# A change to a kernel

A Trainium2 kernel in Tile for eight cores. Each change is traced through the code before it is run; then its result is given, and at the end why.

## The inputs

From the reference program:

~~~python
D_MODEL = 1024
BATCH = 1
SEQ = 256
DEPTH = 2
HEAD_DIM = 64
NSA_HEADS = 12
NSA_KV_HEADS = 4
NSA_GROUP = NSA_HEADS // NSA_KV_HEADS
NSA_WIDTH = NSA_HEADS * HEAD_DIM
NSA_KV_WIDTH = NSA_KV_HEADS * HEAD_DIM
N_BRANCH = 3
CMP_LEN = 32
CMP_STRIDE = 16
CMP_HIDDEN = 4 * HEAD_DIM
SEL_BLOCK = 64
SEL_TOP = 16
WINDOW = 512
Q_BLOCK = 128
GMLP_CHUNK = 128
GMLP_GROUPS = 12
GMLP_WIDTH = 3 * D_MODEL // 4
GMLP_GROUP_DIM = GMLP_WIDTH // GMLP_GROUPS
MEM_LEN = 256
MEM_HEADS = 4
MEM_WIDTH = MEM_HEADS * HEAD_DIM
D_FF = -(-8 * D_MODEL // (3 * 256)) * 256
ROPE_THETA = 10000.0
NORM_EPS = 1e-6
NEG_INF = -1e30
FORCE_BONUS = 1e4
NSA_IN = NSA_WIDTH + 6 * NSA_KV_WIDTH + N_BRANCH * NSA_HEADS + MEM_WIDTH
GMLP_IN = 2 * GMLP_WIDTH + MEM_WIDTH
kernel_name = 'hybrid_gmlp_nsa_interleaved'
_first_inputs = setup_float32
~~~

The reference program's inputs, by name, type and shape, before any split over the cores:

~~~text
x: bfloat16 [1, 256, 1024]
mem: bfloat16 [1, 256, 1024]
norm_mix: bfloat16 [2, 1024]
norm_ffn: bfloat16 [2, 1024]
norm_mem: bfloat16 [2, 1024]
norm_final: bfloat16 [1024]
w_mem_kv: bfloat16 [2, 1024, 512]
ffn_w_gate: bfloat16 [2, 1024, 2816]
ffn_w_up: bfloat16 [2, 1024, 2816]
ffn_w_down: bfloat16 [2, 2816, 1024]
gmlp_w_in: bfloat16 [1, 1024, 1792]
gmlp_v_norm: bfloat16 [1, 768]
gmlp_w_s: bfloat16 [1, 12, 128, 128]
gmlp_b_s: bfloat16 [1, 12, 128]
gmlp_w_out: bfloat16 [1, 1024, 1024]
nsa_w_in: bfloat16 [1, 1024, 2596]
nsa_pe_k: bfloat16 [1, 32, 64]
nsa_pe_v: bfloat16 [1, 32, 64]
nsa_ck_w1: bfloat16 [1, 2048, 256]
nsa_ck_w2: bfloat16 [1, 256, 64]
nsa_cv_w1: bfloat16 [1, 2048, 256]
nsa_cv_w2: bfloat16 [1, 256, 64]
nsa_w_out: bfloat16 [1, 1024, 1024]
~~~

## The kernel

This version passes the check below.

~~~python
import numpy as np
import ml_dtypes
import concourse.bass as bass
from concourse import mybir
BF = mybir.dt.bfloat16
F32 = mybir.dt.float32
A = mybir.AluOpType
ACT = mybir.ActivationFunctionType
AX = mybir.AxisListType.X
G8 = [list(range(8))]
ALL = ("core_a", "core_b", "hbm")
EPS = 1e-6
def input_shard_spec():
    return {
        "ffn_w_gate": (None, None, ALL),
        "ffn_w_up": (None, None, ALL),
        "ffn_w_down": (None, None, ALL),
        "gmlp_w_out": (None, None, ALL),
        "nsa_w_out": (None, None, ALL),
    }
def _tables():
    bf = ml_dtypes.bfloat16
    t = {}
    t["ident"] = np.eye(128, dtype=np.float32).astype(bf)
    s = np.arange(128)
    t["tril"] = (0.5 * (s[:, None] <= s[None, :])).astype(np.float32).astype(bf)
    tok = np.arange(256)
    key = np.arange(256)
    m = np.where(key[None, :] <= tok[:, None], 0.0, -1e30).astype(np.float32)
    m = m.reshape(2, 128, 256)
    t["mask"] = np.stack([m, m.reshape(2, 128, 2, 128).transpose(0, 3, 2, 1).reshape(2, 128, 256)], 2).astype(bf)
    t["half"] = (0.5 * (np.arange(192)[None, :] // 64 == np.arange(3)[:, None])).astype(np.float32).astype(bf)
    ce = np.arange(15) * 16 + 31
    okc = ce[None, :] <= tok[:, None]
    mc = np.where(okc, 0.0, -1e30).astype(np.float32)
    t["maskc"] = np.concatenate([mc, np.zeros((256, 1), np.float32)], 1).reshape(2, 128, 16).astype(bf)
    t["valid"] = okc.any(-1).astype(np.float32).reshape(2, 128, 1)
    half = 32
    inv = (10000.0 ** (-np.arange(half, dtype=np.float32) / half)).astype(np.float32)
    ang = tok[:, None].astype(np.float32) * inv[None, :]
    co, si = np.cos(ang), np.sin(ang)
    cs = np.concatenate([co, co, -si, si], 1).astype(np.float32)
    t["cs"] = cs.reshape(2, 128, 128)
    return t
def kernel(tc, ins, outs):
    nc = tc.nc
    out = outs[0]
    with (
        tc.sbuf_pool(name="sb", bufs=1) as sb,
        tc.tile_pool(name="pp", bufs=7, space=bass.MemoryType.PSUM) as pp,
        tc.tile_pool(name="pw", bufs=1, space=bass.MemoryType.PSUM) as pw,
        nc.allow_non_contiguous_dma("weight slices"),
    ):
        with tc.manual_schedule():
            _body(tc, nc, ins, out, sb, pp, pw)
def _body(tc, nc, ins, out, sb, pp, pw):
    F = {"svA": 1}
    for n in ("E1", "E2", "E4", "E5", "E6", "y"):
        F.update({n + "0": 128, n + "1": 128})
    F.update({"E2s": 2, "E4s": 2, "E6s": 2, "ys0": 1, "ys1": 1, "hk": 32, "hv": 32})
    F.update({f"a{l}{t}": 256 for l in range(2) for t in range(3)})
    tile = lambda n, f: sb.tile([96 if n in ("a02", "a12") else 128, 8, f], F32 if f < 128 else BF, name="ex_" + n)
    bufs = {n: tile(n, f) for n, f in F.items() if n[:2] != "E4" or f < 128}
    e4 = sb.tile([128, 2, 8, 128], BF, name="ex_E4")
    shared = [b[:] for b in bufs.values()] + [e4[:]]
    bufs.update({"E4": e4, "E40": e4[:, 0], "E41": e4[:, 1]})
    with tc.collective(replica_groups=G8, shared_outs=shared, sems=len(bufs)) as cc:
        sems = dict(zip(bufs, cc.sems))
        def send(name, src):
            return cc.remote_dma_broadcast_einops(bufs[name][:], src, remote_sem=sems[name], repeat="R p f -> S p R f")
        def recv(name, inc):
            return cc.wait_inc(sems[name], inc, acquire=[bufs[name][:]])
        _run(tc, nc, ins, out, sb, pp, pw, bufs, send, recv)
def _run(tc, nc, ins, out, sb, pp, pw, bufs, send, recv):
    tab = {k: nc.inline_tensor(v, name="tb_" + k) for k, v in _tables().items()}
    SYNC = mybir.DependencyInfo(mybir.DependencyClass.Sync, mybir.DependencyReason.DATA)
    def T(name, shape, dt=BF, tag=None):
        return sb.tile(shape, dt, name=name, **({"tag": tag} if tag else {}))
    def ps(name, dt=F32, shape=None):
        if shape is None:
            shape = [128, 512] if dt == F32 else [128, 1024]
        return pp.tile(shape, dt, name=name, tag="ps")
    def after(i, gate):
        tc.add_manual_dep(i.ins, gate.ins.name, SYNC, reason="order")
        return i
    def dma(dst, src, gate=None, eng=None):
        i = (eng or nc.sync).dma_start(out=dst, in_=src)
        if gate is not None:
            after(i, gate)
        return i
    def mm(o, l, r, start, stop):
        return nc.tensor.matmul(o, lhsT=l, rhs=r, start=start, stop=stop)
    kp = lambda ap: ap.rearrange("(k p) n -> p k n", p=128)
    def bc(ap, n):
        return ap.unsqueeze(2).to_broadcast([ap.shape[0], ap.shape[1], n])
    wsrc = T("wsrc", [128, 128])
    nc.vector.memset(wsrc[:], 0.5)
    pdum = pw.tile([128, 512], F32, name="pdum")
    def warm(n):
        for _ in range(n):
            mm(pdum[:].rearrange("p (a n) -> p a n", a=4), wsrc[:], wsrc[:].unsqueeze(1).to_broadcast([128, 4, 128]), True, True)
    x, mem = ins["x"], ins["mem"]
    wi, wn, wkvm = ins["gmlp_w_in"], ins["nsa_w_in"], ins["w_mem_kv"]
    ident = T("ident", [128, 128])
    nmix = T("nmix", [16, 128])
    vecs = T("vecs", [32, 128])
    bsr = T("bsr", [3, 128])
    half = T("half", [3, 192])
    memn_ = T("memn_", [128, 2, 1024])
    rows = lambda n: ins[n].rearrange("l (k p) -> (l k) p", p=128)
    dma(memn_[:, 0, :], mem[0, 0:128], eng=nc.scalar)
    dma(nmix[:], rows("norm_mix"), eng=nc.scalar)
    dma(ident[:], tab["ident"][:, :], eng=nc.scalar)
    nc.scalar.preload_act_table(ACT.Gelu_apprx_tanh)
    pid = nc.partition_id()
    c = pid // 4
    j = pid % 4
    xn = T("xn", [128, 1024])
    dma(xn[:], x[0, bass.ds(c * 128, 128), :])
    wv_t = T("wv_t", [128, 8, 256])
    dma(wv_t[:], kp(wi[0])[:, :, bass.ds(j * 192 + 768, 256)])
    dma(memn_[:, 1, :], mem[0, 128:256])
    dma(vecs[0:16, :], rows("norm_mem"))
    dma(vecs[16:32, :], rows("norm_ffn"))
    dma(bsr[:], ins["gmlp_b_s"][0, bass.ds(j * 3, 3)])
    dma(half[:], tab["half"][:, :])
    wmq = T("wmq", [128, 8, 64])
    dma(wmq[:], kp(wi[0])[:, :, bass.ds(j * 64 + 1536, 64)])
    wkvl = [T(f"wkvl{l}", [128, 8, 2, 64]) for l in range(2)]
    def load_kvm(l, i, gate=None):
        dma(wkvl[l][:, :, i, :], kp(wkvm[l])[:, :, bass.ds(j * 64 + 256 * i, 64)], gate)
    load_kvm(0, 0)
    load_kvm(0, 1)
    wu_t = T("wu_t", [128, 8, 256])
    dma(wu_t[:], kp(wi[0])[:, :, bass.ds(j * 192, 256)])
    def load_wout(name, w, gate=None):
        t = T(name, [128, 4, 256])
        dma(t[0:96], w[0, 0:768].rearrange("(j p h) n -> p j (h n)", j=4, h=2), gate)
        dma(t[96:128], w[0, 768:1024].rearrange("(j p h) n -> p j (h n)", j=4, h=2), gate)
        return t
    def load_ffn_up(l, gates):
        g = T(f"wg{l}", [128, 8, 352], tag="wg")
        u = T(f"wup{l}", [128, 8, 352], tag="wup")
        dma(g[:], kp(ins["ffn_w_gate"][l]), gates[0])
        for h in range(2):
            dma(u[:, 4 * h:4 * h + 4], kp(ins["ffn_w_up"][l])[:, 4 * h:4 * h + 4], gates[1 + h])
        return g, u
    def load_ffn_down(l, gate=None):
        a = T(f"wda{l}", [128, 8, 256], tag="wda")
        b = T(f"wdb{l}", [96, 8, 128], tag="wdb")
        v = ins["ffn_w_down"][l].rearrange("(r q) n -> r q n", r=8)
        dma(a[:], v[:, 0:256, :].rearrange("r (p h) n -> p r (h n)", h=2), gate)
        dma(b[:], v[:, 256:352, :].rearrange("r p n -> p r n"), gate)
        return a, b
    ones_b = T("ones_b", [128, 1])
    nc.gpsimd.memset(ones_b[:], 1.0 / 1024)
    mhalf = T("mhalf", [128, 8], F32)
    nc.gpsimd.memset(mhalf[:], -0.5)
    kvn = [T(f"kvn{l}", [128, 2, 129]) for l in range(2)]
    vo = T("vo", [128, 2, 2, 65])
    for l in range(2):
        nc.gpsimd.memset(kvn[l][:, :, 128:129], 1.0)
    nc.gpsimd.memset(vo[:, :, :, 64:65], 1.0)
    ones_r = T("ones_r", [1, 128])
    nc.gpsimd.memset(ones_r[:], 1.0)
    kT = T("kT", [128, 2, 256])
    for b in range(2):
        nc.gpsimd.memset(kT[64 - 64 * b:128 - 64 * b, b, :], 0.0)
    junk = T("junk", [128, 1024])
    junk2 = T("junk2", [128, 1024])
    def rsqrt(name, ms, n, eps=EPS):
        if eps:
            me = T(name + "_e", [128, n], F32)
            nc.vector.tensor_scalar(me[:], ms, eps, None, op0=A.add)
            ms = me[:]
        r = T(name, [128, n], F32)
        nc.gpsimd.tensor_tensor(r[:], ms, mhalf[:, 0:n], op=A.pow)
        return r
    pvec = ps("pvec", BF)
    warm(5)
    nc.tensor.transpose(pvec[:, 0:16], nmix[:], ident[0:16, 0:16])
    warm(3)
    vT = T("vT", [128, 48], F32)
    nc.vector.tensor_copy(vT[:, 0:16], pvec[:, 0:16])
    msm = T("msm", [128, 2], F32)
    nc.vector.scalar_tensor_tensor(junk2[:], memn_[:, 0, :], 1.0 / 1024, memn_[:, 0, :], op0=A.mult, op1=A.mult,
                                   accum_out=msm[:, 0:1])
    msx = T("msx", [128, 1], F32)
    nc.scalar.activation(junk[:], xn[:], ACT.Square, scale=1.0 / 32, accum_out=msx[:])
    xTs = [T("xTa", [128, 5, 128]), T("xTb", [128, 3, 128])]
    xT = lambda k: xTs[k // 5][:, k % 5, :]
    pxt = [ps("pxta", BF), ps("pxtb", BF)]
    for k in range(8):
        o = (k % 5) * 128
        nc.tensor.transpose(pxt[k // 5][:, o:o + 128], xn[:, k * 128:(k + 1) * 128], ident[:])
    for a, b in ((0, 3), (3, 5)):
        nc.vector.tensor_tensor(xTs[0][:, a:b, :], pxt[0][:, a * 128:b * 128].rearrange("p (k n) -> p k n", k=b - a),
                                bc(vT[:, a:b], 128), op=A.mult)
    for k in (5, 6, 7):
        nc.scalar.activation(xT(k), pxt[1][:, (k - 5) * 128:(k - 4) * 128], ACT.Copy, scale=vT[:, k:k + 1])
    rsx = rsqrt("rsx", msx[:], 1)
    pmt = [ps(f"pmt0_{q}", BF) for q in range(3)]
    slot = lambda k: (0, k) if k < 4 else (1 + (k - 4) // 2, k % 2)
    def mem_transposes(pmt, t):
        for k in range(8):
            q, i = slot(k)
            o = i * 256 + t * 128
            nc.tensor.transpose(pmt[q][:, o:o + 128], memn_[:, t, k * 128:(k + 1) * 128], ident[:])
    mem_transposes(pmt, 0)
    pv = ps("pv")
    for k in range(8):
        mm(pv[:, 0:192], xT(k), wv_t[:, k, 0:192], k == 0, k == 7)
    v = T("v", [128, 192], F32)
    nc.scalar.activation(v[:], pv[:, 0:192], ACT.Gelu_apprx_tanh, scale=rsx[:, 0:1])
    sv = T("sv", [128, 1], F32)
    sv_i = nc.scalar.activation(junk[:, 0:192], v[:], ACT.Square, scale=768 ** -0.5, accum_out=sv[:])
    gv = T("gv", [1, 192])
    dma(gv[:], ins["gmlp_v_norm"][0:1, bass.ds(j * 192, 192)], sv_i)
    ws = T("ws", [128, 3, 128])
    dma(ws[:], ins["gmlp_w_s"][0, bass.ds(j * 3, 3)].rearrange("g t s -> t g s"), sv_i)
    tril = T("tril", [128, 128])
    dma(tril[:], tab["tril"][:, :], sv_i)
    xr = T("xr", [128, 2, 128])
    dma(xr[:], x[0, :, bass.ds(pid * 128, 128)].rearrange("(t p) n -> p t n", p=128), sv_i)
    wo0 = load_wout("wo0", ins["gmlp_w_out"], sv_i)
    pvec2 = ps("pvec2", BF)
    nc.tensor.transpose(pvec2[:, 0:32], vecs[:], ident[0:32, 0:32])
    nc.vector.tensor_copy(vT[:, 16:48], pvec2[:, 0:32])
    rsc0 = T("rsc0", [128, 1], F32)
    nc.vector.tensor_scalar(rsc0[:], rsx[:], 0.125, None, op0=A.mult)
    mem_transposes(pmt, 1)
    def mem_evac(l, pmt, n, eng):
        memT = [T(f"memT{l}_{q}", [128, (4, 2, 2)[q], 256], tag=f"memT{q}") for q in range(3)]
        for k in range(8):
            q, i = slot(k)
            src = pmt[q][:, i * 256:(i + 1) * 256]
            g = vT[:, 16 + 8 * l + k:17 + 8 * l + k]
            if k >= n and eng is nc.scalar:
                nc.scalar.activation(memT[q][:, i, :], src, ACT.Copy, scale=g)
            else:
                (eng if k >= n else nc.vector).tensor_scalar(memT[q][:, i, :], src, g, None, op0=A.mult)
        return memT
    memT0 = mem_evac(0, pmt, 6, nc.scalar)
    nc.scalar.activation(junk[:], memn_[:, 1, :], ACT.Square, scale=1.0 / 32, accum_out=msm[:, 1:2])
    nc.scalar.preload_act_table(ACT.Exp)
    svA = bufs["svA"]
    inc0 = send("svA", sv[:])
    rsm = rsqrt("rsm", msm[:], 2)
    w0 = recv("svA", inc0)
    ffn0_g = T("wg0", [128, 8, 352], tag="wg")
    ffn0_u = T("wup0", [128, 8, 352], tag="wup")
    dma(ffn0_g[:], kp(ins["ffn_w_gate"][0]), w0)
    dma(ffn0_u[:, 0:4], kp(ins["ffn_w_up"][0])[:, 0:4], w0)
    wkv = T("wkv", [128, 8, 6, 64])
    def load_wkv(slots, gate):
        for i in slots:
            off = (1280, 1792, 768, 1024, 1536, 2048)[i]
            dma(wkv[:, :, i, :], kp(wn[0])[:, :, bass.ds(j * 64 + off, 64)], gate)
    load_wkv((1,), w0)
    identf = T("identf", [128, 128], F32)
    nc.gpsimd.tensor_copy(identf[:], ident[:])
    kmT = [T(f"kmT{l}", [64, 256]) for l in range(2)]
    qmT = [T(f"qmT{l}", [64, 128]) for l in range(2)]
    pmq = ps("pmq")
    for k in range(8):
        mm(pmq[:, 0:64], xT(k), wmq[:, k, :], k == 0, k == 7)
    pgv = ps("pgv")
    qmr0 = T("qmr0", [128, 64])
    nc.vector.tensor_scalar(qmr0[:], pmq[:, 0:64], rsc0[:, 0:1], None, op0=A.mult)
    pqm0 = ps("pqm0", BF)
    warm(4)
    def mem_kv(l, memT, rsm, between):
        for t in range(2):
            pkvm = ps(f"pkvm{l}_{t}")
            for k in range(8):
                mm(pkvm[:, 0:128], memT[slot(k)[0]][:, slot(k)[1], t * 128:(t + 1) * 128],
                   wkvl[l][:, k].rearrange("p i n -> p (i n)"), k == 0, k == 7)
            nc.vector.tensor_scalar(kvn[l][:, t, 0:128], pkvm[:, 0:128], rsm[:, t:t + 1], None, op0=A.mult)
            if t == 0:
                between()
    def mem_kT(l):
        pkt = ps(f"pkmT{l}", BF)
        for t in range(2):
            nc.tensor.transpose(pkt[0:64, t * 128:(t + 1) * 128], kvn[l][:, t, 0:64], ident[:])
        nc.scalar.copy(kmT[l][:], pkt[0:64, 0:256])
    def queries0():
        nc.tensor.transpose(pqm0[0:64, 0:128], qmr0[:], ident[:])
        nc.vector.tensor_copy(qmT[0][:], pqm0[0:64, 0:128])
    mem_kv(0, memT0, rsm, queries0)
    pu = ps("pu")
    def u_product(k0, k1):
        for k in range(k0, k1):
            mm(pu[:, 0:192], xT(k), wu_t[:, k, 0:192], k == 0, k == 7)
    mm(pgv[:, 0:192], ones_r[:], gv[:], True, True)
    u_product(0, 6)
    mem_kT(0)
    u_product(6, 8)
    vg = T("vg", [128, 192], F32)
    nc.vector.tensor_tensor(vg[:], v[:], pgv[:, 0:192], op=A.mult)
    sv1 = T("sv1", [128, 1], F32)
    nc.vector.tensor_reduce(sv1[:], svA[:, bass.ds(c * 4, 4), 0], axis=AX, op=A.add)
    rsv = rsqrt("rsv", sv1[:], 1)
    class MemAttention:
        def __init__(self, l):
            self.l = l
        def scores(self):
            l = self.l
            self.sc = ps(f"msc{l}")
            mm(self.sc[:, 0:256], qmT[l][:], kmT[l][:], True, True)
            for t in range(2):
                mm(self.sc[:, 256 + t * 128:384 + t * 128], kmT[l][:, t * 128:(t + 1) * 128], qmT[l][:], t == 0, False)
        def max(self):
            self.nm = T(f"mnm{self.l}", [128, 1])
            nc.vector.reduce_max(self.nm[:], self.sc[:, 0:256], axis=AX, negate=True)
        def sub(self):
            mm(self.sc[:, 256:512].rearrange("p (t n) -> p t n", t=2), self.nm[:, 0:1].to_broadcast([128, 128]),
               ident[:].unsqueeze(1).to_broadcast([128, 2, 128]), False, True)
        def exp(self):
            self.pT = T(f"mpT{self.l}", [128, 256])
            nc.scalar.activation(self.pT[:], self.sc[:, 256:512], ACT.Exp)
        def values(self):
            l = self.l
            self.po = ps(f"mpo{l}")
            for t in range(2):
                mm(self.po[:, 0:65], self.pT[:, t * 128:(t + 1) * 128], kvn[l][:, t, 64:129], t == 0, t == 1)
        def recip(self):
            self.rc = T(f"mrc{self.l}", [128, 1], F32)
            nc.vector.reciprocal(self.rc[:], self.po[:, 64:65])
        def out(self, mo):
            nc.scalar.activation(mo[:, 192:256], self.po[:, 0:64], ACT.Copy, scale=self.rc[:, 0:1])
    ma0 = MemAttention(0)
    ma0.scores()
    pws = ps("pws", BF)
    for g in range(3):
        nc.tensor.transpose(pws[:, g * 128:(g + 1) * 128], ws[:, g, :], ident[:])
    z = T("z", [128, 192], F32)
    z2 = T("z2", [128, 192], F32)
    nc.vector.tensor_scalar(z[:], pu[:, 0:192], rsx[:, 0:1], None, op0=A.mult)
    nc.scalar.activation(z2[:], z[:], ACT.Square)
    ma0.max()
    ma0.sub()
    px1 = [ps(f"px1_{t}") for t in range(2)]
    for t in range(2):
        mm(px1[t][:, 0:128], xr[:, t, :], ident[:], True, False)
    nc.vector.scalar_tensor_tensor(z2[:], z2[:], 1.0 / 0.044715, z[:], op0=A.add, op1=A.mult)
    tu = T("tu", [128, 192], F32)
    nc.scalar.activation(tu[:], z2[:], ACT.Tanh, scale=0.044715 * 0.7978845608028654)
    vn = T("vn", [128, 192])
    nc.vector.tensor_scalar(vn[:], vg[:], rsv[:, 0:1], None, op0=A.mult)
    wsT = T("wsT", [128, 3, 128])
    nc.vector.tensor_tensor(wsT[:], pws[:, 0:384].rearrange("p (g n) -> p g n", g=3),
                            tril[:].unsqueeze(1).to_broadcast([128, 3, 128]), op=A.mult)
    ma0.exp()
    pmx = ps("pmx")
    mm(pmx[:, 0:192], bsr[:], half[:], True, False)
    warm(2)
    for g in range(3):
        mm(pmx[:, g * 64:(g + 1) * 64], wsT[:, g, :], vn[:, g * 64:(g + 1) * 64], False, g == 2)
    ma0.values()
    warm(3)
    u = T("u", [128, 192], F32)
    nc.vector.scalar_tensor_tensor(u[:], tu[:], 1.0, z[:], op0=A.add, op1=A.mult)
    mo0 = T("mo0", [128, 256])
    ma0.recip()
    ma0.out(mo0)
    nc.vector.tensor_tensor(mo0[:, 0:192], pmx[:, 0:192], u[:], op=A.mult)
    def gather_features(name, mo, n_warm):
        pt = [ps(f"{name}_pt{h}", BF) for h in range(2)]
        mov = mo[:].rearrange("p (f h) -> p h f", h=2)
        for h in range(2):
            nc.tensor.transpose(pt[h][:, 0:128], mov[:, h, :], ident[:])
        warm(n_warm)
        mine = [T(f"{name}_m{h}", [128, 128]) for h in range(2)]
        incs = []
        for h in range(2):
            m_i = nc.vector.tensor_copy(mine[h][:], pt[h][:, 0:128])
            incs.append(send(f"{name}{h}", mine[h][:]))
        for h in range(2):
            recv(f"{name}{h}", incs[h])
        return [bufs[f"{name}{h}"] for h in range(2)], m_i
    def out_proj(po, every, wo):
        for h in range(2):
            ev = every[h][:].rearrange("p (c j) t -> p j c t", c=2)
            for t in range(2):
                for jj in range(4):
                    mm(po[t][:, 0:128], wo[:, jj, h * 128:(h + 1) * 128], ev[:, jj, t], False, jj == 3 and h == 1)
    def send_x(name, px, gain, x_, n_warm):
        sq = T(f"{name}_sq", [128, 256])
        xg = [T(f"{name}_xg{t}", [128, 128]) for t in range(2)]
        st = T(f"{name}_st", [128, 2], F32)
        pst = ps(f"{name}_ps")
        hv = lambda t: slice(t * 128, (t + 1) * 128)
        nc.vector.tensor_scalar(xg[0][:], px[0][:, 0:128], gain, None, op0=A.mult)
        inc0 = send(name + "0", xg[0][:])
        nc.scalar.activation(sq[:, hv(1)], px[1][:, 0:128], ACT.Square)
        nc.scalar.activation(sq[:, hv(0)], px[0][:, 0:128], ACT.Square)
        for t in (1, 0):
            mm(pst[:, t:t + 1], sq[:, hv(t)], ones_b[:], True, True)
        nc.vector.tensor_scalar(xg[1][:], px[1][:, 0:128], gain, None, op0=A.mult)
        st_i = nc.vector.tensor_scalar(st[:], pst[:, 0:2], EPS / 8, None, op0=A.add)
        incs = send(name + "s", st[:])
        inc1 = send(name + "1", xg[1][:])
        for t in range(2):
            nc.scalar.copy(x_[:, hv(t)], px[t][:, 0:128])
        warm(n_warm)
        recv(name + "0", inc0)
        recv(name + "s", incs)
        recv(name + "1", inc1)
        return [bufs[name + "0"], bufs[name + "1"]], st_i
    def norms(name):
        ss = T(f"{name}_ss", [128, 2], F32)
        nc.vector.tensor_reduce(ss[:], bufs[name + "s"][:].rearrange("p r t -> p t r"), axis=AX, op=A.add)
        return rsqrt(f"{name}_rs", ss[:], 2, 0)
    def ffn_act(l, every, rs, wg, wu, loads=None):
        rb = T(f"rb{l}", [128, 256], F32)
        rows_ = (128, 128, 96)
        cols = (slice(0, 256, 2), slice(1, 256, 2), slice(256, 352))
        pg, pu_, incs = {}, {}, {}
        s1 = [T(f"s1_{l}_{t}", [128, 256], F32, tag=f"s1_{t}") for t in range(3)]
        s2 = [T(f"s2_{l}_{t}", [128, 256], F32, tag=f"s2_{t}") for t in range(3)]
        def product(p, w, t, tiles=(0, 1)):
            for tt in tiles:
                for k in range(8):
                    mm(p[0:rows_[t], tt * 128:(tt + 1) * 128], w[:, k, cols[t]], every[tt][:, k, :], k == 0, k == 7)
        def gate(t):
            m = rows_[t]
            nc.vector.tensor_tensor(s1[t][0:m], pg[t][0:m, 0:256], rb[0:m], op=A.mult)
            nc.scalar.activation(s1[t][0:m], s1[t][0:m], ACT.Silu)
        def up(t):
            m = rows_[t]
            nc.vector.tensor_tensor(s2[t][0:m], pu_[t][0:m, 0:256], rb[0:m], op=A.mult)
        def scale(t):
            m = rows_[t]
            nc.vector.tensor_tensor(s1[t][0:m], s1[t][0:m], rb[0:m], op=A.mult)
        def finish(t):
            m = rows_[t]
            mine = T(f"act_m{l}_{t}", [m, 256])
            m_i = nc.vector.tensor_tensor(mine[:], pu_[t][0:m, 0:256] if t == 2 else s2[t][0:m], s1[t][0:m], op=A.mult)
            if loads is not None:
                loads(t, m_i)
            incs[t] = send(f"a{l}{t}", mine[:])
        def banks(t):
            pg[t], pu_[t] = ps(f"pg{l}_{t}"), ps(f"pu{l}_{t}")
            if t == 2:
                pg[3] = ps(f"pg{l}_3")
        banks(0)
        pr = ps(f"prs{l}")
        product(pg[0], wg, 0, (0,))
        product(pu_[0], wu, 0, (0,))
        product(pg[0], wg, 0, (1,))
        for tt in range(2):
            mm(pr[:, tt * 128:(tt + 1) * 128], rs[:, tt:tt + 1].to_broadcast([128, 128]), identf[:], True, True)
        nc.scalar.copy(rb[:], pr[:, 0:256])
        product(pu_[0], wu, 0, (1,))
        banks(1)
        product(pg[1], wg, 1)
        product(pu_[1], wu, 1)
        for t in range(2):
            gate(t)
            up(t)
            finish(t)
            if t == 0:
                banks(2)
                for tt in range(2):
                    product(pg[2 + tt], wg, 2, (tt,))
                product(pu_[2], wu, 2)
        m = rows_[2]
        for tt in range(2):
            o = slice(tt * 128, (tt + 1) * 128)
            nc.vector.tensor_tensor(s1[2][0:m, o], pg[2 + tt][0:m, o], rb[0:m, o], op=A.mult)
            nc.scalar.activation(s1[2][0:m, o], s1[2][0:m, o], ACT.Silu)
        scale(2)
        finish(2)
        for t in range(3):
            recv(f"a{l}{t}", incs[t])
        return [bufs[f"a{l}{t}"] for t in range(3)]
    nc.scalar.preload_act_table(ACT.Silu)
    e1, m1 = gather_features("E1", mo0, 5)
    dma(ffn0_u[:, 4:8], kp(ins["ffn_w_up"][0])[:, 4:8], m1)
    load_wkv((0,), m1)
    gcol = T("gcol", [128, 5], F32)
    nc.vector.tensor_copy(gcol[:].unsqueeze(2), vT[:, 0:48].rearrange("p (a k) -> p a k", k=8)[:, 1:6, bass.ds(pid, 1)])
    g_ffn0, g_mix1, g_ffn1 = gcol[:, 3:4], gcol[:, 0:1], gcol[:, 4:5]
    out_proj(px1, e1, wo0)
    x1 = T("x1", [128, 256], F32)
    pmt1 = [ps(f"pmt1_{q}", BF) for q in range(3)]
    e2, st2 = send_x("E2", px1, g_ffn0, x1, 0)
    mem_transposes(pmt1, 0)
    mem_transposes(pmt1, 1)
    px2 = [ps(f"px2_{t}") for t in range(2)]
    for t in range(2):
        mm(px2[t][:, 0:128], identf[:], x1[:, t * 128:(t + 1) * 128], True, False)
    rs2 = norms("E2")
    memT1 = mem_evac(1, pmt1, 4, nc.scalar)
    ffd0 = load_ffn_down(0, st2)
    wq = T("wq", [128, 8, 256])
    cs = T("cs", [128, 2, 128], F32)
    pe = T("pe", [8, 2, 128])
    w2 = T("w2", [128, 2, 2, 64])
    mask = T("mask", [128, 2, 256])
    maskc = T("maskc", [128, 16])
    valid = T("valid", [128, 1], F32)
    for l in range(2):
        load_kvm(1, l, st2)
    dma(cs[:], tab["cs"].rearrange("t p n -> p t n"), st2)
    for i, n in enumerate(("k", "v")):
        dma(pe[:, i, :], ins[f"nsa_pe_{n}"][0].rearrange("(m l) d -> m (l d)", l=2)[bass.ds(c * 8, 8)], st2)
        dma(w2[:, i], kp(ins[f"nsa_c{n}_w2"][0]), st2)
    def loads0(t, gate):
        if t == 2:
            dma(wq[:], kp(wn[0])[:, :, bass.ds(j * 192, 256)], gate)
    a0 = ffn_act(0, e2, rs2, ffn0_g, ffn0_u, loads0)
    nc.scalar.preload_act_table(ACT.Exp)
    def down_T(po, evs, t, wda, wdb):
        for tt in range(2):
            for r in range(8):
                l = wda[:, r, t * 128:(t + 1) * 128] if t < 2 else wdb[:, r, :]
                mm(po[tt][:, 0:128], l, evs[t][:, r, tt * 128:(tt + 1) * 128], False, t == 2 and r == 7)
    for t in range(3):
        down_T(px2, a0, t, *ffd0)
    x2 = T("x2", [128, 256], F32)
    e4, st4 = send_x("E4", px2, g_mix1, x2, 0)
    w2f = T("w2f", [128, 2, 2, 64], F32)
    nc.scalar.activation(w2f[:], w2[:], ACT.Copy, scale=0.5)
    w2k = T("w2k", [128, 2, 2, 64], F32)
    nc.gpsimd.tensor_copy(w2k[:], w2f[:, 0].unsqueeze(2).to_broadcast([128, 2, 2, 64]))
    rs4 = []
    mem_kv(1, memT1, rsm, lambda: rs4.append(norms("E4")))
    (rs4,) = rs4
    kb = [T(f"kb{i}", [128, 16, 8]) for i in range(2)]
    ppe = ps("ppe", BF)
    for i in range(2):
        nc.tensor.transpose(ppe[:, i * 8:(i + 1) * 8], pe[:, i, :], ident[0:8, 0:8])
    load_wkv((2, 3, 4, 5), st4)
    dma(mask[:], tab["mask"][bass.ds(c, 1)].rearrange("o p a n -> (o p) a n"), st4)
    cmp_w1 = {n: T(n + "w1", [128, 8, 256]) for n in ("ck", "cv")}
    dma(cmp_w1["ck"][:], kp(ins["nsa_ck_w1"][0, bass.ds(c * 1024, 1024)]), st4)
    wqg = T("wqg", [128, 8, 73])
    dma(wqg[:, :, 0:64], kp(wn[0])[:, :, bass.ds(j * 64 + 2340, 64)], st4)
    dma(wqg[:, :, 64:73], kp(wn[0])[:, :, bass.ds(j * 9 + 2304, 9)], st4)
    dma(cmp_w1["cv"][:], kp(ins["nsa_cv_w1"][0, bass.ds(c * 1024, 1024)]), st4)
    dma(maskc[:], tab["maskc"][bass.ds(c, 1)].rearrange("o p n -> (o p) n"), st4)
    dma(valid[:], tab["valid"][bass.ds(c, 1)].rearrange("o p n -> (o p) n"), st4)
    wo1 = load_wout("wo1", ins["nsa_w_out"], st4)
    ffn1 = load_ffn_up(1, [st4] * 3)
    gfin = T("gfin", [128, 128])
    dma(gfin[:], ins["norm_final"][bass.ds(pid * 128, 128)].unsqueeze(0).to_broadcast([128, 128]), st4)
    for i in range(2):
        nc.scalar.copy(kb[i][:, 15, :], ppe[:, i * 8:(i + 1) * 8])
    xo = T("xo", [128, 8, 128])
    nc.vector.tensor_copy(xo[:].unsqueeze(1), bufs["E4"][:, bass.ds(c, 1)])
    csr = T("csr", [128, 2, 128], F32)
    rsc = T("rsc", [128, 1], F32)
    nc.vector.tensor_scalar(rsc[:], rs4[:, bass.ds(c, 1)], 0.125, None, op0=A.mult)
    nc.vector.tensor_scalar(csr[:, 0, :], cs[:, 0, :], rs4[:, 0:1], None, op0=A.mult)
    nc.scalar.activation(csr[:, 1, :], cs[:, 1, :], ACT.Copy, scale=rs4[:, 1:2])
    hrs = T("hrs", [128, 1], F32)
    nc.vector.tensor_scalar(hrs[:], rsc[:], 4.0, None, op0=A.mult)
    cso = T("cso", [128, 128], F32)
    nc.gpsimd.tensor_scalar(cso[:].unsqueeze(1), cs[:, bass.ds(c, 1), :], rsc[:, 0:1], None, op0=A.mult)
    pk = ps("pk")
    for t in range(2):
        for k in range(8):
            mm(pk[:, t * 128:(t + 1) * 128], e4[t][:, k, :],
               wkv[:, k, 0:2, :].rearrange("p s n -> p (s n)"), k == 0, k == 7)
    mem_kT(1)
    pq = ps("pq")
    for k in range(8):
        mm(pq[:, 0:192], xo[:, k, :], wq[:, k, 0:192], k == 0, k == 7)
    pkm = ps("pkm")
    def cmp_keys(t):
        for k in range(8):
            mm(pkm[:, t * 64:(t + 1) * 64], e4[t][:, k, :], wkv[:, k, 2, :], k == 0, k == 7)
    gt = T("gt", [128, 3, 3], F32)
    qmr1 = T("qmr1", [128, 64])
    pvv = {}
    def v_product(t, k0, k1):
        if k0 == 0:
            pvv[t] = ps(f"pvv{t}")
        for k in range(k0, k1):
            mm(pvv[t][:, 0:192], e4[t][:, k, :],
               wkv[:, k, 3:6, :].rearrange("p s n -> p (s n)"), k == 0, k == 7)
    vcm = [T(f"vcm{t}", [128, 64]) for t in range(2)]
    def v_copy(t):
        nc.scalar.activation(vo[:, t, :, 0:64], pvv[t][:, 64:192].rearrange("p (b n) -> p b n", b=2), ACT.Copy,
                             scale=rs4[:, t:t + 1])
        nc.scalar.activation(vcm[t][:], pvv[t][:, 0:64], ACT.Copy, scale=rs4[:, t:t + 1])
    def rope(name, shape, src, co, si, dst):
        t1 = T(name + "_1", shape, F32)
        t2 = T(name + "_2", shape, F32)
        nc.vector.tensor_tensor(t1[:], src, co, op=A.mult)
        for h in range(2):
            o = slice(32 * h, 32 * h + 32)
            i_ = slice(32 - 32 * h, 64 - 32 * h)
            ix = (slice(None),) * (len(shape) - 1)
            nc.vector.tensor_tensor(t2[ix + (o,)], src[ix + (i_,)], si[ix + (o,)], op=A.mult)
        nc.vector.tensor_tensor(dst, t1[:], t2[:], op=A.add)
    kr = T("kr", [128, 2, 2, 64])
    kcr = T("kcr", [128, 2, 64])
    qr = T("qr", [128, 3, 64])
    rope("krope", [128, 2, 2, 64], pk[:, 0:256].rearrange("p (t s n) -> p t s n", t=2, s=2),
         csr[:, :, 0:64].unsqueeze(2).to_broadcast([128, 2, 2, 64]),
         csr[:, :, 64:128].unsqueeze(2).to_broadcast([128, 2, 2, 64]), kr[:])
    cmp_keys(0)
    pkt = ps("pkt", BF)
    for t in range(2):
        nc.tensor.transpose(pkt[:, t * 128:(t + 1) * 128], kr[:, t].rearrange("p s n -> p (s n)"), ident[:])
    cmp_keys(1)
    for b in range(2):
        nc.scalar.copy(kT[64 * b:64 * b + 64, b, :], pkt[64 * b:64 * b + 64, 0:256])
    v_product(0, 0, 6)
    rope("qrope", [128, 3, 64], pq[:, 0:192].rearrange("p (h n) -> p h n", h=3),
         cso[:, 0:64].unsqueeze(1).to_broadcast([128, 3, 64]), cso[:, 64:128].unsqueeze(1).to_broadcast([128, 3, 64]), qr[:])
    pqt = ps("pqt", BF)
    qT = T("qT", [128, 3, 128])
    for h in range(3):
        for b in range(2):
            nc.tensor.transpose(pqt[64 * b:64 * b + 64, h * 128:(h + 1) * 128], qr[:, h, :], ident[:])
    nc.scalar.copy(qT[:].rearrange("p h n -> p (h n)"), pqt[:, 0:384])
    v_product(0, 6, 8)
    v_product(1, 0, 5)
    rope("kcrope", [128, 2, 64], pkm[:, 0:128].rearrange("p (t n) -> p t n", t=2), csr[:, :, 0:64], csr[:, :, 64:128], kcr[:])
    idp = ident[:].rearrange("p (n l) -> p l n", l=2)
    pkb = {}
    def blocks(i, eng):
        pkb[i] = ps(f"pkb{i}")
        for t in range(2):
            for l in range(2):
                mm(pkb[i][64 * l:64 * l + 64, 64 * t:64 * t + 64], (kcr[:, t, :], vcm[t][:])[i], idp[:, l], True, True)
        win = pkb[i][:, 0:128].rearrange("p (a m) -> p a m", m=8)
        eng(kb[i][:, 0:15, :], win[:, bass.ds(c, 15), :])
    nm = T("nm", [128, 3, 2])
    pns, pss, pTs, pos_ = {}, {}, {}, {}
    def scores(h):
        pns[h] = ps(f"pn{h}")
        for b in range(2):
            mm(pns[h][:, b * 256:(b + 1) * 256], qT[:, h, :], kT[:, b, :], True, True)
    def scores_T(h):
        pss[h] = ps(f"ps{h}")
        mm(pss[h][:, 0:512].rearrange("p (b n) -> p b n", b=2), ident[:],
           mask[:, 1, :].unsqueeze(1).to_broadcast([128, 2, 256]), True, False)
        for b in range(2):
            for t in range(2):
                o = (2 * b + t) * 128
                mm(pss[h][:, o:o + 128], kT[:, b, t * 128:(t + 1) * 128], qT[:, h, :],
                   False, False)
    def row_max(h):
        for b in range(2):
            nc.vector.tensor_tensor_reduce(out=(junk, junk2)[b][:, 0:256], in0=pns[h][:, b * 256:(b + 1) * 256], in1=mask[:, 0, :],
                                           scale=-1.0, scalar=3e38, op0=A.add, op1=A.min, accum_out=nm[:, h, b:b + 1])
    def sub(h):
        for b in range(2):
            mm(pss[h][:, b * 256:(b + 1) * 256].rearrange("p (t n) -> p t n", t=2),
               nm[:, h, b:b + 1].to_broadcast([128, 128]), ident[:].unsqueeze(1).to_broadcast([128, 2, 128]), False, b == 1)
    def exps(h):
        pTs[h] = T(f"pT{h}", [128, 512])
        nc.scalar.activation(pTs[h][:], pss[h][:, 0:512], ACT.Exp)
    def values(h, i, n):
        if i == 0:
            pos_[h] = ps(f"po{h}")
            pos_[h + 1] = pos_[h]
        for b in range(2):
            for t in range(2):
                o = (2 * b + t) * 128
                mm(pos_[h][:, (2 * i + b) * 65:(2 * i + b) * 65 + 65], pTs[h][:, o:o + 128], vo[:, t, b, :], t == 0, t == 1)
    coef = T("coef", [128, 3, 2], F32)
    ob = T("ob", [128, 3, 2, 64], F32)
    osum = T("osum", [128, 3, 64], F32)
    def combine(h, n):
        po = pos_[h][:, 0:130 * n].rearrange("p (h b n) -> p h b n", h=n, b=2)
        hs = slice(h, h + n)
        nc.vector.reciprocal(coef[:, hs, :].unsqueeze(3), po[:, :, :, 64:65])
        nc.vector.tensor_tensor(coef[:, hs, :], coef[:, hs, :], gt[:, hs, 1:3], op=A.mult)
        nc.vector.tensor_tensor(ob[:, hs], po[:, :, :, 0:64], coef[:, hs, :].unsqueeze(3).to_broadcast([128, n, 2, 64]),
                                op=A.mult)
        nc.vector.tensor_tensor(osum[:, hs], ob[:, hs, 0], ob[:, hs, 1], op=A.add)
    th = T("th", [128, 2, 2, 15], F32)
    s2 = T("s2", [128, 2, 2, 15], F32)
    hh = T("hh", [128, 2, 2, 15], F32)
    hx = T("hx", [128, 2, 32], F32)
    hs_ = T("hs_", [128, 2, 2, 16], F32)
    def hidden(i, n):
        pt = ps(f"phid{i}")
        for ht in range(2):
            for m in range(8):
                mm(pt[:, ht * 16:ht * 16 + 16], cmp_w1[n][:, m, ht * 128:(ht + 1) * 128], kb[i][:, :, m], m == 0, m == 7)
        nc.vector.tensor_copy(hx[:, i], pt[:, 0:32])
        e = ("hk", "hv")[i]
        recv(e, send(e, hx[:, i]))
    def hidden_sum(i):
        e = bufs[("hk", "hv")[i]]
        nc.vector.tensor_tensor(hs_[:, i].rearrange("p a n -> p (a n)").unsqueeze(1), e[:, bass.ds(j, 1), :],
                                e[:, bass.ds(j + 4, 1), :], op=A.add)
        nc.vector.tensor_tensor(hh[:, i], hs_[:, i, :, 0:15], hs_[:, i, :, 15:16].to_broadcast([128, 2, 15]), op=A.add)
    def hidden_tanh(i):
        nc.scalar.activation(th[:, i], hh[:, i], ACT.Tanh, scale=0.5)
    def hidden_silu(i):
        nc.vector.scalar_tensor_tensor(s2[:, i], th[:, i], 1.0, hh[:, i], op0=A.add, op1=A.mult)
    ma1 = MemAttention(1)
    gtv = T("gtv", [128, 3], F32)
    mo1 = T("mo1", [128, 256])
    scores(0)
    row_max(0)
    blocks(0, nc.scalar.copy)
    v_copy(0)
    v_product(1, 5, 8)
    scores(1)
    hidden(0, "ck")
    row_max(1)
    v_copy(1)
    scores_T(0)
    sub(0)
    exps(0)
    scores(2)
    row_max(2)
    pqg = ps("pqg")
    for k in range(8):
        mm(pqg[:, 0:73], xo[:, k, :], wqg[:, k, :], k == 0, k == 7)
    nc.scalar.activation(qmr1[:], pqg[:, 0:64], ACT.Copy, scale=rsc[:, 0:1])
    nc.scalar.activation(gt[:].rearrange("p h b -> p (h b)"), pqg[:, 64:73], ACT.Tanh, scale=hrs[:, 0:1])
    blocks(1, nc.scalar.copy)
    scores_T(1)
    sub(1)
    exps(1)
    pqm1 = ps("pqm1", BF)
    nc.tensor.transpose(pqm1[0:64, 0:128], qmr1[:], ident[:])
    nc.scalar.copy(qmT[1][:], pqm1[0:64, 0:128])
    hidden(1, "cv")
    hidden_sum(0)
    hidden_tanh(0)
    scores_T(2)
    sub(2)
    exps(2)
    hidden_silu(0)
    ma1.scores()
    ma1.max()
    values(0, 0, 1)
    pkc = ps("pkc")
    for ht in range(2):
        mm(pkc[:, 0:15], w2k[:, ht].rearrange("p a n -> p (a n)"), s2[:, 0, ht, :], ht == 0, ht == 1)
    kst = T("kst", [128, 15])
    nc.vector.tensor_copy(kst[:], pkc[:, 0:15])
    nc.vector.tensor_tensor(kst[64:128], pkc[64:128, 0:15], kst[64:128], op=A.subtract)
    ma1.sub()
    ma1.exp()
    pcs = ps("pcs")
    for h in range(3):
        o = pcs[:, h * 16:h * 16 + 15]
        mm(o, ident[:], maskc[:, 0:15], True, False)
        mm(o, qT[:, h, :], kst[:], False, True)
    nc.vector.tensor_scalar(gt[:], gt[:], 0.5, 0.5, op0=A.mult, op1=A.add)
    pcv = pcs[:, 0:48].rearrange("p (h n) -> p h n", h=3)[:, :, 0:15]
    cmx = T("cmx", [128, 3], F32)
    nc.vector.reduce_max(cmx[:], pcv, axis=AX)
    cd = T("cd", [128, 3, 15], F32)
    nc.vector.tensor_tensor(cd[:], pcv, bc(cmx[:], 15), op=A.subtract)
    ce = T("ce", [128, 3, 15])
    ce32 = T("ce32", [128, 3, 15], F32)
    nc.scalar.activation(ce32[:], cd[:], ACT.Exp)
    hidden_sum(1)
    hidden_tanh(1)
    nc.vector.tensor_scalar(gtv[:], gt[:, :, 0], valid[:, 0:1], None, op0=A.mult)
    csum = T("csum", [128, 3], F32)
    nc.vector.tensor_reduce(csum[:], ce32[:], axis=AX, op=A.add)
    hidden_silu(1)
    coc = T("coc", [128, 3], F32)
    nc.vector.reciprocal(coc[:], csum[:])
    values(1, 0, 2)
    values(2, 1, 2)
    ma1.values()
    nc.vector.tensor_tensor(coc[:], coc[:], gtv[:], op=A.mult)
    pvc = ps("pvc")
    for ht in range(2):
        mm(pvc[0:15, 0:64], s2[:, 1, ht, :], w2f[:, 1, ht, :], ht == 0, ht == 1)
    nc.vector.tensor_tensor(ce[:], ce32[:], bc(coc[:], 15), op=A.mult)
    pct = ps("pct", BF)
    for h in range(3):
        nc.tensor.transpose(pct[0:15, h * 128:(h + 1) * 128], ce[:, h, :], ident[:])
    vc = T("vc", [15, 64])
    nc.scalar.copy(vc[:], pvc[0:15, 0:64])
    ma1.recip()
    pcT = T("pcT", [15, 3, 128])
    nc.scalar.copy(pcT[:].rearrange("p h n -> p (h n)"), pct[0:15, 0:384])
    ma1.out(mo1)
    combine(0, 1)
    combine(1, 2)
    warm(1)
    poc = ps("poc")
    for h in range(3):
        mm(poc[:, h * 64:(h + 1) * 64], pcT[:, h, :], vc[:], True, True)
    nc.vector.tensor_tensor(mo1[:, 0:192], poc[:, 0:192], osum[:].rearrange("p h n -> p (h n)"), op=A.add)
    nc.scalar.preload_act_table(ACT.Silu)
    e5, _ = gather_features("E5", mo1, 3)
    px3 = [ps(f"px3_{t}") for t in range(2)]
    for t in range(2):
        mm(px3[t][:, 0:128], identf[:], x2[:, t * 128:(t + 1) * 128], True, False)
    warm(1)
    out_proj(px3, e5, wo1)
    x3 = T("x3", [128, 256], F32)
    warm(1)
    e6, st6 = send_x("E6", px3, g_ffn1, x3, 4)
    rs6 = norms("E6")
    ffd1 = load_ffn_down(1, st6)
    a1 = ffn_act(1, e6, rs6, *ffn1)
    wda, wdb = ffd1
    y = T("y", [128, 2, 128])
    sty = T("sty", [128, 2], F32)
    pos = [ps(f"px4_{tt}") for tt in range(2)]
    for tt in range(2):
        mm(pos[tt][:, 0:128], x3[:, tt * 128:(tt + 1) * 128], identf[:], True, False)
    for t in range(3):
        for tt in range(2):
            for r in range(8):
                w = wda[:, r, t * 128:(t + 1) * 128] if t < 2 else wdb[:, r, :]
                mm(pos[tt][:, 0:128], a1[t][:, r, tt * 128:(tt + 1) * 128], w, False, t == 2 and r == 7)
    rsy, ot = [], []
    inc = {}
    for tt in range(2):
        po = pos[tt]
        nc.scalar.activation(junk[:, 0:128], po[:, 0:128], ACT.Square, scale=1.0 / 32, accum_out=sty[:, tt:tt + 1])
        inc["s", tt] = send(f"ys{tt}", sty[:, tt:tt + 1])
        nc.vector.tensor_tensor(y[:, tt, :], po[:, 0:128], gfin[:], op=A.mult)
        inc[tt] = send(f"y{tt}", y[:, tt, :])
    for tt in range(2):
        recv(f"ys{tt}", inc["s", tt])
        ss = T(f"ys_{tt}", [128, 1], F32)
        nc.vector.tensor_reduce(ss[:], bufs[f"ys{tt}"][:, :, 0], axis=AX, op=A.add)
        rsy.append(rsqrt(f"rsy{tt}", ss[:], 1))
    outv = out[0].rearrange("(t p) n -> p t n", p=128)
    for tt in range(2):
        recv(f"y{tt}", inc[tt])
        ye = bufs[f"y{tt}"]
        o = T(f"ot{tt}", [128, 8, 128])
        nc.vector.tensor_scalar(o[:, 0:5], ye[:, 0:5], rsy[tt][:, 0:1], None, op0=A.mult)
        nc.scalar.activation(o[:, 5:8], ye[:, 5:8], ACT.Copy, scale=rsy[tt][:, 0:1])
        (nc.sync, nc.scalar)[tt].dma_start(out=outv[:, tt, :], in_=o[:].rearrange("p r n -> p (r n)"))
~~~

## The check

Each version is built for the chip and then run in the instruction-level simulator with its race detector on. The run must end, and the outputs must be finite and agree with the reference within bounds. A version can fail by a data race, a semaphore race, a deadlock, NaN or inf, wrong values, a read of memory that it has not written, or a refusal by the build. The simulator fills memory that was never written with NaN and refuses most reads of bytes that still belong to an earlier tile. Tile gives a tile its slot at its first write; tiles of one tag take their slots in the order in which the code first writes them, while other ready work may be reordered; a deadlock over slots is found when the kernel is built.

## Change 1, to the kernel above

~~~diff
--- before.py
+++ after.py
@@ -240,12 +240,11 @@
             else:
                 (eng if k >= n else nc.vector).tensor_scalar(memT[q][:, i, :], src, g, None, op0=A.mult)
         return memT
-    memT0 = mem_evac(0, pmt, 6, nc.scalar)
+    memT0 = mem_evac(0, pmt, 6, nc.gpsimd)
     nc.scalar.activation(junk[:], memn_[:, 1, :], ACT.Square, scale=1.0 / 32, accum_out=msm[:, 1:2])
     nc.scalar.preload_act_table(ACT.Exp)
     svA = bufs["svA"]
     inc0 = send("svA", sv[:])
-    rsm = rsqrt("rsm", msm[:], 2)
     w0 = recv("svA", inc0)
     ffn0_g = T("wg0", [128, 8, 352], tag="wg")
     ffn0_u = T("wup0", [128, 8, 352], tag="wup")
@@ -258,7 +257,6 @@
             dma(wkv[:, :, i, :], kp(wn[0])[:, :, bass.ds(j * 64 + off, 64)], gate)
     load_wkv((1,), w0)
     identf = T("identf", [128, 128], F32)
-    nc.gpsimd.tensor_copy(identf[:], ident[:])
     kmT = [T(f"kmT{l}", [64, 256]) for l in range(2)]
     qmT = [T(f"qmT{l}", [64, 128]) for l in range(2)]
     pmq = ps("pmq")
@@ -267,6 +265,8 @@
     pgv = ps("pgv")
     qmr0 = T("qmr0", [128, 64])
     nc.vector.tensor_scalar(qmr0[:], pmq[:, 0:64], rsc0[:, 0:1], None, op0=A.mult)
+    rsm = rsqrt("rsm", msm[:], 2)
+    nc.gpsimd.tensor_copy(identf[:], ident[:])
     pqm0 = ps("pqm0", BF)
     warm(4)
     def mem_kv(l, memT, rsm, between):
@@ -353,17 +353,16 @@
     ma0.exp()
     pmx = ps("pmx")
     mm(pmx[:, 0:192], bsr[:], half[:], True, False)
-    warm(2)
     for g in range(3):
         mm(pmx[:, g * 64:(g + 1) * 64], wsT[:, g, :], vn[:, g * 64:(g + 1) * 64], False, g == 2)
     ma0.values()
-    warm(3)
+    warm(2)
     u = T("u", [128, 192], F32)
     nc.vector.scalar_tensor_tensor(u[:], tu[:], 1.0, z[:], op0=A.add, op1=A.mult)
     mo0 = T("mo0", [128, 256])
+    nc.vector.tensor_tensor(mo0[:, 0:192], pmx[:, 0:192], u[:], op=A.mult)
     ma0.recip()
     ma0.out(mo0)
-    nc.vector.tensor_tensor(mo0[:, 0:192], pmx[:, 0:192], u[:], op=A.mult)
     def gather_features(name, mo, n_warm):
         pt = [ps(f"{name}_pt{h}", BF) for h in range(2)]
         mov = mo[:].rearrange("p (f h) -> p h f", h=2)
@@ -541,10 +540,6 @@
     dma(cmp_w1["cv"][:], kp(ins["nsa_cv_w1"][0, bass.ds(c * 1024, 1024)]), st4)
     dma(maskc[:], tab["maskc"][bass.ds(c, 1)].rearrange("o p n -> (o p) n"), st4)
     dma(valid[:], tab["valid"][bass.ds(c, 1)].rearrange("o p n -> (o p) n"), st4)
-    wo1 = load_wout("wo1", ins["nsa_w_out"], st4)
-    ffn1 = load_ffn_up(1, [st4] * 3)
-    gfin = T("gfin", [128, 128])
-    dma(gfin[:], ins["norm_final"][bass.ds(pid * 128, 128)].unsqueeze(0).to_broadcast([128, 128]), st4)
     for i in range(2):
         nc.scalar.copy(kb[i][:, 15, :], ppe[:, i * 8:(i + 1) * 8])
     xo = T("xo", [128, 8, 128])
@@ -608,7 +603,6 @@
     cmp_keys(1)
     for b in range(2):
         nc.scalar.copy(kT[64 * b:64 * b + 64, b, :], pkt[64 * b:64 * b + 64, 0:256])
-    v_product(0, 0, 6)
     rope("qrope", [128, 3, 64], pq[:, 0:192].rearrange("p (h n) -> p h n", h=3),
          cso[:, 0:64].unsqueeze(1).to_broadcast([128, 3, 64]), cso[:, 64:128].unsqueeze(1).to_broadcast([128, 3, 64]), qr[:])
     pqt = ps("pqt", BF)
@@ -617,8 +611,8 @@
         for b in range(2):
             nc.tensor.transpose(pqt[64 * b:64 * b + 64, h * 128:(h + 1) * 128], qr[:, h, :], ident[:])
     nc.scalar.copy(qT[:].rearrange("p h n -> p (h n)"), pqt[:, 0:384])
-    v_product(0, 6, 8)
-    v_product(1, 0, 5)
+    v_product(0, 0, 8)
+    v_product(1, 0, 1)
     rope("kcrope", [128, 2, 64], pkm[:, 0:128].rearrange("p (t n) -> p t n", t=2), csr[:, :, 0:64], csr[:, :, 64:128], kcr[:])
     idp = ident[:].rearrange("p (n l) -> p l n", l=2)
     pkb = {}
@@ -684,9 +678,10 @@
         for ht in range(2):
             for m in range(8):
                 mm(pt[:, ht * 16:ht * 16 + 16], cmp_w1[n][:, m, ht * 128:(ht + 1) * 128], kb[i][:, :, m], m == 0, m == 7)
-        nc.vector.tensor_copy(hx[:, i], pt[:, 0:32])
+        hx_i = nc.vector.tensor_copy(hx[:, i], pt[:, 0:32])
         e = ("hk", "hv")[i]
         recv(e, send(e, hx[:, i]))
+        return hx_i
     def hidden_sum(i):
         e = bufs[("hk", "hv")[i]]
         nc.vector.tensor_tensor(hs_[:, i].rearrange("p a n -> p (a n)").unsqueeze(1), e[:, bass.ds(j, 1), :],
@@ -703,7 +698,7 @@
     row_max(0)
     blocks(0, nc.scalar.copy)
     v_copy(0)
-    v_product(1, 5, 8)
+    v_product(1, 1, 8)
     scores(1)
     hidden(0, "ck")
     row_max(1)
@@ -725,7 +720,11 @@
     pqm1 = ps("pqm1", BF)
     nc.tensor.transpose(pqm1[0:64, 0:128], qmr1[:], ident[:])
     nc.scalar.copy(qmT[1][:], pqm1[0:64, 0:128])
-    hidden(1, "cv")
+    hx_i = hidden(1, "cv")
+    wo1 = load_wout("wo1", ins["nsa_w_out"], hx_i)
+    ffn1 = load_ffn_up(1, [hx_i] * 3)
+    gfin = T("gfin", [128, 128])
+    dma(gfin[:], ins["norm_final"][bass.ds(pid * 128, 128)].unsqueeze(0).to_broadcast([128, 128]), hx_i)
     hidden_sum(0)
     hidden_tanh(0)
     scores_T(2)
~~~

### Trace

1. The hunks in order.
 - `mem_evac(0, pmt, 6, ...)`: the engine argument goes from `nc.scalar` to `nc.gpsimd`. It touches the three PSUM tiles `pmt0_0..2` (pool `pp`, tag "ps"), the SBUF tiles `memT0_0..2` and the columns of `vT`.
 - `rsm = rsqrt("rsm", msm[:], 2)` and the `identf` copy move from around the `svA` receive to after `qmr0`. All SBUF.
 - `warm(2)` before the `pmx` products goes, and the `warm(3)` after `ma0.values()` becomes `warm(2)`. Bank of `pdum`.
 - The `mo0[:, 0:192]` product moves ahead of `ma0.recip()` and `ma0.out(mo0)`.
 - The loads of `wo1`, `ffn1` and `gfin` move from behind `st4` to behind `hx_i`. Tags "wg" and "wup".
 - `v_product` is split differently: (0,0,8), (1,0,1), then (1,1,8). Banks `pvv0`, `pvv1`.
 - `hidden` keeps and returns `hx_i`.

2. First hunk. The loop is `for k in range(8)`, with n = 6 and `eng` = `nc.gpsimd`. `slot` gives k=0 → (0,0), k=3 → (0,3), k=4 → (1,0), k=6 → (2,0), k=7 → (2,1).
 - k=0: `k >= n and eng is nc.scalar` is False, since 0 < 6. The else branch picks `nc.vector`, which reads `pmt[0][:, 0:256]` and writes `memT[0][:, 0, :]`. VectorE may read PSUM.
 - k=5: still `nc.vector`, on `pmt[1][:, 256:512]`.
 - k=6: `k >= n` is True, but `eng is nc.scalar` is now False. The else branch evaluates `(eng if k >= n else nc.vector)` to `nc.gpsimd`, so the instruction is `nc.gpsimd.tensor_scalar(memT[2][:, 0, :], pmt[2][:, 0:256], vT[:, 22:23], ...)`.
 - k=7: the same on `pmt[2][:, 256:512]`, with `vT[:, 23:24]`.

3. Question: is `pmt[2]` really in PSUM at that point? `pmt = [ps(f"pmt0_{q}", BF) for q in range(3)]`, and `ps` returns `pp.tile(...)`; `pp` is opened with `space=bass.MemoryType.PSUM`. `mem_transposes` writes it by `nc.tensor.transpose`, and no line copies it to SBUF between. So the source operand of the k=6 and k=7 instructions is a PSUM access pattern.

4. Is that operand legal for the engine? The Trainium skill's "PSUM — Partial Sum Buffer" page gives GpSimd neither PSUM reads nor PSUM writes, and says that an op of that engine with a PSUM operand fails the verifier of the compiler back end. The engine is named explicitly through `nc.gpsimd`, not `nc.any`, so nothing reroutes it. The passing version took the `nc.scalar.activation(..., ACT.Copy, scale=g)` branch for k=6 and 7, which the same page allows. The two new instructions are therefore refused. Their other operands are fine: `memT[2]` and `vT` are SBUF tiles, and `vT[:, 16:48]` was written by the copy from `pvec2`.

5. Does the second call share this? `memT1 = mem_evac(1, pmt1, 4, nc.scalar)` is unchanged: k=4..7 take the ScalarE branch. Only the layer-0 call is affected.

6. Second hunk: who reads `rsm` and `identf` first? `rsm` is first used in `mem_kv(0, memT0, rsm, queries0)`, which comes after its new place. `msm[:, 0:1]` is written by the VectorE square and `msm[:, 1:2]` by the ScalarE square, both earlier in the code. `identf` is first used at `px2`, far later. `rsqrt` issues a VectorE add into `rsm_e`, then `nc.gpsimd.tensor_tensor` with `op=A.pow`, all in SBUF. The neighbours on VectorE are `qmr0` before and `queries0` or the `kvn` scaling after. The old order of `rsm` before `identf` on GpSimd is kept. No read precedes its write.

7. Third hunk: `warm` only writes `pdum`, with start and stop True, and nothing reads `pdum`. Removing repeats takes away no wait that another tile needs. `pmx` still opens with `mm(pmx[:, 0:192], bsr[:], half[:], True, False)`, and the three group products add with start False. Order on TensorE is unchanged apart from the missing fillers.
 `mo0[:, 0:192]` reads `pmx` and `u`, both written above it; `u` is written just before, on VectorE. `ma0.out(mo0)` writes the disjoint columns 192:256, after `recip` produces `rc`. Both parts still precede `gather_features("E1", mo0, 5)`. The hunk closes.

8. `v_product`: `v_product(0, 0, 8)` creates `pvv[0]`, since k0 = 0, and runs k=0..7 with start at 0 and stop at 7. `v_product(1, 0, 1)` creates `pvv[1]` and runs k=0 with start True, stop False. `v_product(1, 1, 8)` runs k=1..7, with start False throughout and stop at 7. Each k occurs once per t. `v_copy(0)` follows the full t=0 product, and `v_copy(1)` follows `v_product(1, 1, 8)`.
 In slot order, `pqt` is now first written before `pvv0`. Tiles open around there are `pkm`, `pqt`, `pvv0`, `pvv1`, then `pn0` and `pkb0`: six of seven, and `pk`, `pkt` and `pq` have had their readers by then. No cycle shows.

9. Loads behind `hx_i`: `hidden` returns the VectorE copy of `pt` into `hx[:, i]`, which has `.ins` as `after` needs. `wo1` is first read in `out_proj(px3, e5, wo1)`, `ffn1` in `ffn_act(1, ...)` and `gfin` in the `y` product, all later in the code. The tiles `wg1` and `wup1` take the tag slots of `wg0` and `wup0`, whose last readers are the layer-0 products, finished before `px2` can feed `E4`. With `bufs=1` the new first write waits for that release. No name is used before it is bound.

10. Weighing. Every hunk from the second on closes on its own lines. The first does not: for k=6 and 7 the branch selects GpSimd with a PSUM source, on every build, whatever the schedule. That is met before any instruction runs, so nothing at run time can come ahead of it. The forecast is a refusal by the build for an operand that the engine cannot reach.

Verdict before the run: the build refuses it (chance of passing: 2 in 100).

### Result

The version was refused by the build.

~~~text
ValueError: I-281 (InstTensorScalarPtr): ins[0], tensor 'pmt0_2_226', is in PSUM, which the Pool engine (nc.gpsimd) cannot read or write, and the compiler refuses it. Issue this instruction on nc.vector or nc.scalar, or give it a tensor in SBUF
~~~

## Trying a fix

Steps 2 to 4 found this fault: ins[0] of the refused Pool instruction, tensor `pmt0_2_226`, is the `pmt[2]` operand there, refused at I-281. The repair can name an engine with PSUM access; `nc.vector` provides it and still relieves ScalarE, as the change intended.

~~~diff
--- before.py
+++ after.py
@@ -241,5 +241,5 @@
                 (eng if k >= n else nc.vector).tensor_scalar(memT[q][:, i, :], src, g, None, op0=A.mult)
         return memT
-    memT0 = mem_evac(0, pmt, 6, nc.gpsimd)
+    memT0 = mem_evac(0, pmt, 6, nc.vector)
     nc.scalar.activation(junk[:], memn_[:, 1, :], ACT.Square, scale=1.0 / 32, accum_out=msm[:, 1:2])
     nc.scalar.preload_act_table(ACT.Exp)
~~~

With `nc.vector`, k=6 and k=7 take the same `tensor_scalar` branch as k=0 to 5, reading PSUM with a column of `vT` as scalar. No tile or bank is added, so the seven "ps" slots see the same order of first writes. The remaining risk is a second fault in the moved loads or the `v_product` split, hidden by the build refusal; on the printed lines neither shows a cycle or an early read. Chance of passing: 93 in 100.

The patched version passed the check.

The run confirms that the patched version, not run on a chip, builds and meets the check in full. The patch cures the fault: `nc.vector` may read the PSUM source, and no ordering is added. It gives up the move of k = 6 and 7 to GpSimd and puts all eight copies of layer 0 on VectorE; `nc.scalar` at the same place would also be legal. The other hunks passed together, none tested alone.

## Why change 1 failed

The deciding rule stands in the message and in the Trainium skill's page "PSUM — Partial Sum Buffer" alike: GpSimd can neither read nor write PSUM. Before the change, the test `eng is nc.scalar` sent k = 6 and 7 to `nc.scalar.activation(..., ACT.Copy, scale=g)`, and ScalarE may read PSUM, so the `else` line never met `nc.gpsimd`. With `nc.vector` that line names an engine with PSUM access for every k.

On a chip. The build refuses this version, so no program exists and nothing reaches a chip.

The trace in hindsight. The forecast was right. Steps 2 to 4 decided it: the branch taken at k = 6, the memory space of pool `pp`, and the engine rule. The refusal alone showed nothing of steps 6 to 9. The patched version keeps the hunks that they read, and it passed, which agrees with their finding of no further fault, though no hunk was run alone. Step 8's slot reasoning remains an argument from the order of first writes; the pass shows that no deadlock arose, not that its count of open tiles is exact.

To carry over. When a change swaps the engine passed to a helper, follow the argument through the helper's branches, including `is` tests on the engine, and check the memory of every operand of the instruction that results; a GpSimd instruction may have none in PSUM.
